# A change to a kernel

A Trainium2 kernel in raw Bass. Each change is traced through the code before it is run; then its result is given, and at the end why.

## The inputs

From the reference program:

~~~python
D_MODEL = 1024
BATCH = 1
SEQ = 1024
DEPTH = 1
DEC_BATCH = 8
DEC_SEQ = 4
PAST_LEN = 256
PAGE_SIZE = 128
H_A = 4
DK_A = 128
DV_A = 128
CONV_A = 4
DELTA_CHUNK = 64
QKV_A = 2 * H_A * DK_A + H_A * DV_A
H_B = 4
DH_B = 64
DV_B = 2 * DH_B
Q_BLOCK = 128
NUM_BUCKETS = 32
MAX_DISTANCE = 128
NEG_INF = -1e30
BRANCH_W = H_A * DV_A
D_FF = 2816
CONV_F = 3
EPS = 1e-6
SPLIT_SIZES = (QKV_A, H_A * DV_A, H_A, H_A, H_B * 2 * DH_B, H_B * 2 * DH_B, H_B * DV_B, D_MODEL, D_MODEL)
N_IN = QKV_A + H_A * DV_A + 2 * H_A + 2 * H_B * 2 * DH_B + H_B * DV_B + 2 * D_MODEL
kernel_name = 'hybrid_gdn_diffattn_convffn_step'
~~~

The reference program's inputs, by name, type and shape:

~~~text
x_prompt: float32 [1, 1024, 1024]
x_sample: float32 [8, 4, 1024]
cache_k: float32 [1, 20, 128, 4, 128]
cache_v: float32 [1, 20, 128, 4, 128]
state_delta: float32 [1, 8, 4, 128, 128]
state_conv_a: float32 [1, 8, 3, 1536]
state_conv_ffn: float32 [1, 8, 2, 5632]
page_table: int32 [8, 2]
rel_bias: float32 [32, 4]
norm_mix: float32 [1, 1024]
w_in: float32 [1, 1024, 5640]
conv_a: float32 [1, 4, 1536]
a_log: float32 [1, 4]
dt_bias: float32 [1, 4]
onorm_a: float32 [1, 128]
qnorm_b: float32 [1, 64]
knorm_b: float32 [1, 64]
lam_q1: float32 [1, 64]
lam_k1: float32 [1, 64]
lam_q2: float32 [1, 64]
lam_k2: float32 [1, 64]
subln_b: float32 [1, 128]
w_branch: float32 [1, 2, 512, 1024]
w_o: float32 [1, 1024, 1024]
norm_ffn: float32 [1, 1024]
w_up: float32 [1, 1024, 5632]
conv_f: float32 [1, 3, 5632]
conv_f_b: float32 [1, 5632]
w_down: float32 [1, 2816, 1024]
~~~

## The kernel

This version passes the check below. Parts that the changes do not touch are left out, as marked.

~~~python
import math
from contextlib import ExitStack
import numpy as np
import concourse.bass as bass
from concourse import mybir
F32 = mybir.dt.float32
F32R = mybir.dt.float32r
I32 = mybir.dt.int32
ALU = mybir.AluOpType
ACT = mybir.ActivationFunctionType
AX = mybir.AxisListType
P = 128
# ... lines 13 to 21 left out
H = 4
# ... lines 23 to 41 left out
LEVELS = 7
# ... lines 43 to 53 left out
def constants():
# ... lines 55 to 57 left out
    parts = {"ident": i == j, "ones": i >= 0 * j, "triu": i <= j, "neglow": -1.0 * (j < i)}
    for b in range(LEVELS):
        low = (i >> (b + 1) == j >> (b + 1)) & (i >> b & 1 == 1) & (j >> b & 1 == 0)
        parts[f"low{b}"], parts[f"up{b}"] = low, low.T
# ... lines 62 to 85 left out
class Links:
    def __init__(self, eng, sem, base=0):
        self.eng, self.sem, self.base, self.n = eng, sem, base, 0
    def __call__(self, ins):
        self.n += 1
        ins.then_inc(self.sem, 1)
        self.eng.wait_ge(self.sem, self.base + self.n)
# ... lines 93 to 98 left out
def over(ap, n):
    return ap.unsqueeze(2).to_broadcast([ap.shape[0], ap.shape[1], n])
def repeat(ap, n):
    return ap.unsqueeze(1).to_broadcast([ap.shape[0], n, ap.shape[1]])
def hd(ap, h=H):
    return ap.rearrange("p (h n) -> p h n", h=h)
def rsqrt(dve, link, out, x, work):
    link(dve.tensor_scalar(work.bitcast(I32), x.bitcast(I32), 1, None, ALU.logical_shift_right))
    link(dve.tensor_scalar(out.bitcast(I32), work.bitcast(I32), -1.0, RSQRT_MAGIC, ALU.mult, ALU.add))
# ... lines 108 to 153 left out
    def c(self, name, n=P):
        a, b = CONST_AT[name]
        return self.const[0:n, a:b]
def load_stage(k):
    nc, d = k.nc, k.d
    sb = k.area("ld", M_H, M_BIAS)
    with ExitStack() as ctx:
# ... lines 161 to 180 left out
        def _(act):
# ... lines 182 to 184 left out
            for buf, name in ((k.qw, "qnorm_b"), (k.kw, "knorm_b"), (k.alog, "a_log"), (k.dtb, "dt_bias")):
                act.dma_start(buf[:, :], d[name].partition_broadcast(P).rearrange("p a n -> p (a n)")).then_inc(small_in, 16)
# ... lines 187 to 194 left out
            for h in range(H):
                act.wait_ge(rows_done, h + 1)
                act.activation(rows[:, h, :], prow[h][:, 0:ML], ACT.Copy).then_inc(rows_sb, 1)
# ... lines 198 to 210 left out
            act.activation(k.sbias[:, :], p16[:, 0:PAST + QN], ACT.Copy).then_inc(b16_sb, 1)
        @block.vector
        def _(dve):
            link = Links(dve, steps)
# ... lines 215 to 240 left out
class Stream:
# ... lines 242 to 252 left out
    def high(self, act, u, i, kc, first):
# ... lines 254 to 256 left out
        act.activation(self.hi[u][:, 0:kc, :], self.raw[u][:, 0:kc, :], ACT.Copy).then_inc(self.hi_ready[u], 1)
    def low(self, dve, u, i, kc):
# ... lines 259 to 261 left out
    def multiply(self, pe, u, i, ps, actH, actL, kc):
        pe.wait_ge(self.lo_ready[u], i + 1)
        for b in range(NB):
            cols = slice(b * BW, (b + 1) * BW)
# ... lines 266 to 271 left out
    ins = pe.matmul(out, w[1], a[0], start=False, stop=stop)
    if stop and done is not None:
        ins.then_inc(done, 1)
def turn_stage(k):
    nc, d = k.nc, k.d
    with ExitStack() as ctx:
# ... lines 278 to 295 left out
        def _(pe):
            for t in range(PT + 1):
# ... lines 298 to 301 left out
                for c in range(KC):
                    ins = pe.transpose(pt[:, 2 * (t % 2) + c // 4, c % 4 * P:c % 4 * P + n], x[0:n, t % 2, c * P:c * P + P], k.c("ident", n)[:, 0:n])
# ... lines 304 to 312 left out
        def _(act):
            store(act, lambda o, i: act.activation(o, i, ACT.Copy), 0)
# ... lines 315 to 317 left out
def norm_stage(k, pre, xT, weight, hH, hL, sb, pad):
    nc = k.nc
    with ExitStack() as ctx:
        sem = lambda n: k.sem(f"{pre}_{n}")
        squared, summed, steps, rooted, scaled, high, low, low_pool, padded = (
            sem(n) for n in ("squared", "summed", "steps", "rooted", "scaled", "high", "low", "low_pool", "padded"))
# ... lines 324 to 329 left out
        def _(act):
# ... lines 331 to 336 left out
            for c in range(KC):
                act.wait_ge(scaled, c + 1)
                act.activation(hH[:, c, 0:T], sq[:, c % 2, :], ACT.Copy).then_inc(high, 1)
# ... lines 340 to 347 left out
        def _(pool):
            if pad:
                for buf in (hH, hL):
                    pool.memset(buf[:, :, T:TPAD].bitcast(F32), 0.0).then_inc(padded, 1)
# ... lines 352 to 355 left out
        def _(dve):
            link = Links(dve, steps)
# ... lines 358 to 361 left out
            def lower(c):
                dve.wait_ge(high, c + 1)
                dve.tensor_tensor(hL[:, c, 0:T], sq[:, 0, :], hH[:, c, 0:T].bitcast(F32), ALU.subtract).then_inc(low, 1)
            for c in range(KC):
                if c >= 2:
                    dve.wait_ge(*((low_pool, c // 2) if c % 2 else (low, c // 2)))
# ... lines 368 to 370 left out
def conv_proj_stage(k):
# ... lines 372 to 377 left out
    with ExitStack() as ctx:
# ... lines 379 to 384 left out
        saved, taps_in, taps_turned, taps_sb, zeroed, last_turned, last_sb, last_out, chain, pool_held = (
            sem(n) for n in ("saved", "taps_in", "taps_turned", "taps_sb", "zeroed", "last_turned", "last_sb", "last_out", "chain", "pool_held"))
# ... lines 387 to 431 left out
        def _(pe):
            pe.wait_ge(taps_in, 32)
            for c in range(CA):
                if c >= 2:
                    pe.wait_ge(taps_sb, c - 1)
                pe.transpose(pt[:, c % 2, 0:NH + TA], nat[:, c * P:(c + 1) * P], k.c("ident", NH + TA)[:, 0:NH + TA]).then_inc(taps_turned, 1)
# ... lines 438 to 444 left out
            for c in range(CA):
                if c >= 8:
                    pe.wait_ge(last_sb, 1)
                ins = pe.transpose(pt[0:LAST, c // 4 % 2, c % 4 * P:c % 4 * P + P], last[:, c, :], k.c("ident"))
# ... lines 449 to 451 left out
        def _(act):
            for u in range(2):
                w.high(act, u, 0, KC, True)
            def conv(i, first, final):
                for u in range(2):
# ... lines 457 to 461 left out
                    for b in range(NB):
                        lo, hi = b * BW, min(SEQ, (b + 1) * BW)
                        act.activation(raw[u][:, R + lo:R + hi], ps[u][:, b, 0:hi - lo], ACT.Copy)
                    act.activation(samp[u][:, :, R:R + QN], ps[u][:, NB - 1, BW - NS:BW].rearrange("p (s c) -> p s c", s=NSEQ),
                                   ACT.Copy).then_inc(evac_done[u], 1)
# ... lines 467 to 490 left out
        def _(dve):
            for u in range(2):
                dve.memset(raw[u][:, 0:R], 0.0).then_inc(zeroed, 1)
                w.low(dve, u, 0, KC)
# ... lines 495 to 499 left out
            def conv(i, first):
                link = Links(dve, chain, 2 * (TA + 1) * i)
                for u in range(2):
                    c = 2 * i + u
                    w.low(dve, u, i + 1, KC)
# ... lines 505 to 514 left out
            for u in range(2):
                w.low(dve, u, CPAIR + 1, KC)
# ... lines 517 to 519 left out
def gate_proj_stage(k):
    nc, d = k.nc, k.d
    with ExitStack() as ctx:
# ... lines 523 to 571 left out
        def _(dve):
            for u in range(2):
                w.low(dve, u, 0, KC)
            def step(i):
                for u in range(2):
                    w.low(dve, u, i, KC)
            with dve.Fori(1, KC) as i:
                step(i)
def gates_stage(k):
    nc, d = k.nc, k.d
    with ExitStack() as ctx:
# ... lines 583 to 597 left out
        def _(pe):
            pe.wait_ge(split, 2)
            for t in range(PT + 1):
                cols = slice(t * P, t * P + P)
# ... lines 602 to 614 left out
        def _(dve):
            link = Links(dve, steps)
# ... lines 617 to 622 left out
            link(dve.tensor_tensor(aa[:, :, :], ba[:, :, H:2 * H], repeat(k.dtb[:, :], PT + 1), ALU.add))
# ... lines 624 to 628 left out
            link(dve.tensor_tensor(mod[:, :, :], mod[:, :, :], repeat(k.alog[:, :], PT + 1), ALU.mult))
            link(dve.tensor_scalar(k.g[:, :, :], mod[:, :, :], -1.0, None, ALU.mult))
def delta_stage(k, sample):
# ... lines 632 to 636 left out
    HN = H * n
    tri, neglow = ("s_triu", "s_neglow") if sample else ("triu", "neglow")
    tot = "s_same" if sample else "ones"
    with ExitStack() as ctx:
        sem = lambda s: k.sem(f"{pre}_{s}")
        (staged, gb_staged, identity_set, raw_turned, sums_done, gp_ready, row_done, gc_done, negd_ready, kdx_ready, exps_done,
         masks_done, qk_scaled, kv_scaled, qk_turned, qkT_ready, qg_ready, kk_done, m_ready, a_ready, x_done,
         xs_ready, zu_done, zl_done, level_done, w_done, w_ready, v_done, v_ready, o_done, su_done, s_ready,
         osum_done, o_scaled, o_turned, out_ready, chain, pchain, achain, upd_done, state_in, state_out, held, pool_held) = (sem(s) for s in (
             "staged", "gb_staged", "identity_set", "raw_turned", "sums", "gp", "row", "gc", "negd", "kdx", "exps", "masks",
             "qk_scaled", "kv_scaled", "qk_turned", "qkT", "qg", "kk", "m", "a", "x", "xs", "zu", "zl", "level",
             "w", "w_ready", "v", "v_ready", "o", "su", "s", "osum", "o_scaled", "o_turned", "out", "chain",
# ... lines 649 to 663 left out
        m, aT, U, L, xs = (sb(s, [n, HN]) for s in ("m", "aT", "U", "L", "xs"))
        vn = sb("vn", [n, W])
        B = [k.ps(ctx, f"{pre}_b{i}") for i in range(8)]
# ... lines 667 to 676 left out
        ident = k.c("ident")
# ... lines 678 to 704 left out
        def _(pool):
            def tile(t, i, first):
# ... lines 707 to 713 left out
                for buf in (U, L):
                    pool.tensor_copy(hd(buf[:, :]), repeat(ident[0:n, 0:n], H)).then_inc(identity_set, 1)
                pool.wait_ge(exps_done, i + 1)
                link = Links(pool, pchain, 3 * i)
                if not first:
                    pool.wait_ge(m_ready, i)
                link(pool.tensor_tensor(hd(esl[:, :]), hd(es[:, :]), repeat(k.c(neglow, n), H), ALU.mult))
# ... lines 721 to 723 left out
                link(pool.tensor_tensor(hd(esu[:, :]), hd(es[:, :]), repeat(k.c(tri, n), H), ALU.mult))
# ... lines 725 to 731 left out
        def _(pe):
            if sample:
                pe.wait_ge(state_in, 16)
            def tile(t, i, first):
                pe.wait_ge(stage_in, 16 * i + 16)
                pe.wait_ge(gb_staged, 2 * i + 2)
                if not first:
                    pe.wait_ge(level_done, (2 * levels - 1) * i)
# ... lines 740 to 742 left out
                for c in range(CA):
                    ins = pe.transpose(B[c // H][0:n, c % H * P:c % H * P + P], stage[:, c, :], ident)
# ... lines 745 to 753 left out
                for h in range(H):
                    pe.transpose(B[5][:, h * n:h * n + n], qn[:, h * P:h * P + P], ident[0:n, 0:n])
                for h in range(H):
                    ins = pe.transpose(B[6][:, h * n:h * n + n], kn[:, h * P:h * P + P], ident[0:n, 0:n])
                ins.then_inc(qk_turned, 1)
                pe.wait_ge(qkT_ready, i + 1)
                for h in range(H):
                    s = slice(h * n, h * n + n)
                    pe.matmul(B[0][0:n, s], kT[:, s], kT[:, s], start=True, stop=True)
                for h in range(H):
                    s = slice(h * n, h * n + n)
# ... lines 765 to 768 left out
                for l in range(levels):
                    if l:
                        pe.wait_ge(level_done, (2 * levels - 1) * i + 2 * l)
                    if l == 1:
                        pe.wait_ge(a_ready, i + 1)
                    for h in range(H):
                        s = slice(h * n, h * n + n)
                        ins = pe.matmul(B[2][0:n, s], m[:, s], U[:, s] if l else ident[0:n, 0:n], start=True, stop=True)
                    ins.then_inc(x_done, 1)
                    if l:
                        pe.wait_ge(xs_ready, (levels - 1) * i + l)
                        for h in range(H):
                            s = slice(h * n, h * n + n)
                            ins = pe.matmul(B[0][0:n, s], L[:, s], xs[:, s], start=True, stop=True)
                        ins.then_inc(zu_done, 1)
                        if l < levels - 1:
                            for h in range(H):
                                s = slice(h * n, h * n + n)
                                ins = pe.matmul(B[1][0:n, s], xs[:, s], L[:, s], start=True, stop=True)
                            ins.then_inc(zl_done, 1)
                pe.wait_ge(level_done, (2 * levels - 1) * (i + 1))
                for h in range(H):
                    ins = pe.matmul(B[3][:, h * n:h * n + n], kbg[:, h * P:h * P + P], U[:, h * n:h * n + n], start=True, stop=True)
                ins.then_inc(w_done, 1)
                if not sample:
# ... lines 794 to 796 left out
                    else:
                        pe.wait_ge(chain, 1)
                    for h in range(H):
                        s = slice(h * P, h * P + P)
                        pe.matmul(B[4][:, s], U[:, s], vb[:, s], start=True, stop=False)
# ... lines 802 to 805 left out
                    for h in range(H):
                        s = slice(h * P, h * P + P)
# ... lines 808 to 810 left out
                    for h in range(H):
                        s = slice(h * P, h * P + P)
# ... lines 813 to 815 left out
                    for h in range(H):
                        s = slice(h * P, h * P + P)
                        ins = pe.transpose(B[7][:, s], on[:, s], ident)
                    ins.then_inc(o_turned, 1)
                else:
                    for h in range(H):
                        pe.matmul(B[7][:, h * n:h * n + n], vb[:, h * P:h * P + P], U[:, h * n:h * n + n], start=True, stop=True)
# ... lines 823 to 831 left out
                    for h in range(H):
                        ins = pe.transpose(B[3][0:n, h * P:h * P + P], vnT[:, h * n:h * n + n], ident)
# ... lines 834 to 850 left out
        def _(act):
            def tile(t, i, first):
                link = Links(act, achain, (2 * H + (0 if sample else H)) * i)
# ... lines 854 to 874 left out
                act.activation(qT[:, :], B[5][:, 0:HN], ACT.Copy)
                act.activation(kT[:, :], B[6][:, 0:HN], ACT.Copy).then_inc(qkT_ready, 1)
                for l in range(1, levels):
# ... lines 878 to 880 left out
                    act.activation(xs[:, :], B[2][0:n, 0:HN], ACT.Copy).then_inc(xs_ready, 1)
                act.wait_ge(w_done, i + 1)
                act.activation(wT[:, :], B[3][:, 0:HN], ACT.Copy).then_inc(w_ready, 1)
                if not sample:
                    act.wait_ge(v_done, i + 1)
                    act.activation(vn[:, :], B[4][:, :], ACT.Copy).then_inc(v_ready, 1)
# ... lines 887 to 892 left out
        def _(dve):
            pr = 0 if sample else 1
            if not sample:
                dve.memset(S[:, :, :], 0.0).then_inc(chain, 1)
            per_tile = [0]
            def tile(t, i, first):
                link = Links(dve, chain, pr + per_tile[0] * i)
                dve.wait_ge(gb_staged, 2 * i + 2)
                dve.tensor_tensor(hd(gp[:, :]), repeat(k.c(tri, n)[:, 0:n], H), over(gb[:, 0:H], n), ALU.mult)
                if sample:
                    dve.tensor_tensor(gm[:, :, :], over(k.c("s_seq", n), H), repeat(gb[:, 0:H], NSEQ), ALU.mult).then_inc(gp_ready, 1)
# ... lines 904 to 931 left out
                for l in range(levels):
                    up = repeat(k.c(f"up{l}", n)[:, 0:n].bitcast(I32), H)
                    low = repeat(k.c(f"low{l}", n)[:, 0:n].bitcast(I32), H)
                    if l == 0:
                        hold(dve, x_done, levels * i + 1, held)
                        dve.copy_predicated(hd(U[:, :]), up, hd(B[2][0:n, 0:HN])).then_inc(level_done, 1)
                        dve.copy_predicated(hd(L[:, :]), low, hd(m[:, :])).then_inc(level_done, 1)
                    else:
                        dve.wait_ge(level_done, (2 * levels - 1) * i + 2 * l)
                        hold(dve, zu_done, (levels - 1) * i + l, held)
                        dve.copy_predicated(hd(U[:, :]), up, hd(B[0][0:n, 0:HN])).then_inc(level_done, 1)
                        if l < levels - 1:
                            hold(dve, zl_done, (levels - 2) * i + l, held)
                            dve.copy_predicated(hd(L[:, :]), low, hd(B[1][0:n, 0:HN])).then_inc(level_done, 1)
                if not sample:
# ... lines 947 to 962 left out
                    per_tile[0] = link.n
# ... lines 964 to 970 left out
                for h in range(H):
                    ins = dve.tensor_tensor(hd(vm[:, h, :], NSEQ), repeat(vn[:, h * P:h * P + P], NSEQ), over(k.c("s_seq", n), DH), ALU.mult)
# ... lines 973 to 993 left out
def qkv_stage(k):
    nc, d = k.nc, k.d
    G = 2 * H
    with ExitStack() as ctx:
# ... lines 998 to 1036 left out
        def _(pe):
            def turn(j):
# ... lines 1039 to 1042 left out
                for h in range(H):
                    ins = pe.transpose(pt[j % 2][:, h * P:h * P + n], nrm[0:n, j % 2, h * P:h * P + P], k.c("ident", n)[:, 0:n])
                ins.then_inc(turned, 1)
            for g in range(3):
                for t in range(NT):
# ... lines 1048 to 1051 left out
                    cols = slice(t * P, t * P + P)
# ... lines 1053 to 1060 left out
        def _(act):
            def high(g):
# ... lines 1063 to 1065 left out
                for c in range(KC):
                    act.activation(wH[:, c, :], wb[:, c, :], ACT.Copy).then_inc(w_high, 1)
            high(0)
            for j in range(3 * NT):
# ... lines 1070 to 1073 left out
                if j < 2 * NT:
                    if j >= 2:
                        act.wait_ge(normed, j - 1)
                    act.activation(raw[0:n, j % 2, :], ps[j % 4][0:n, :], ACT.Copy).then_inc(copied, 1)
# ... lines 1078 to 1081 left out
                else:
                    act.activation(k.v[0:n, j % NT, :], ps[j % 4][0:n, :], ACT.Copy).then_inc(copied, 1)
        @block.vector
        def _(dve):
# ... lines 1086 to 1090 left out
            def low(g):
# ... lines 1092 to 1094 left out
            link = Links(dve, steps)
            low(0)
            for j in range(2 * NT):
                n = n_of(j % NT)
                if j % NT == NT - 1:
                    low(j // NT + 1)
# ... lines 1101 to 1112 left out
                dve.tensor_tensor(out, out, repeat(weight[0:n, :], G), ALU.mult).then_inc(normed, 1)
# ... lines 1114 to 1129 left out
def mixers_stage(k):
    nc, d = k.nc, k.d
    HN = H * P
# ... lines 1133 to 1140 left out
    with ExitStack() as ctx:
        sem = lambda s: k.sem(f"dp_{s}")
        (staged, stage_in, gb_staged, identity_set, raw_turned, sums_done, gp_ready, gc_done, gc_read, row_done, negd_ready, exps_done,
         masks_done, qk_scaled, kv_scaled, qk_turned, qkT_ready, qg_ready, kk_done, m_ready, a_ready, x_done,
         xs_ready, zu_done, zl_done, level_done, w_done, w_ready, v_done, v_ready, o_done, su_done, s_ready,
         osum_done, o_scaled, o_turned, out_ready, chain, pchain, achain, state_out, held, pool_held) = (sem(s) for s in (
             "staged", "stage_in", "gb_staged", "identity_set", "raw_turned", "sums", "gp", "gc", "gc_read", "row", "negd", "exps",
             "masks", "qk_scaled", "kv_scaled", "qk_turned", "qkT", "qg", "kk", "m", "a", "x", "xs", "zu", "zl", "level",
             "w", "w_ready", "v", "v_ready", "o", "su", "s", "osum", "o_scaled", "o_turned", "out", "chain",
             "pchain", "achain", "state_out", "held", "pool_held"))
        atsem = lambda s: k.sem(f"at_{s}")
        (at_staged, scored, maxed, exped, weighed, turned, moved, summed, o_saved, squared, o_normed, ob_turned,
         ob_ready, ob_out, at_chain, at_held) = (atsem(s) for s in (
             "staged", "scored", "maxed", "exped", "weighed", "turned", "moved", "summed", "o_saved", "squared",
             "o_normed", "ob_turned", "ob_ready", "ob_out", "chain", "held"))
# ... lines 1156 to 1166 left out
        m, aT, U, L, xs = (sb(s, [P, HN]) for s in ("m", "aT", "U", "L", "xs"))
# ... lines 1168 to 1170 left out
        B = [k.ps(ctx, f"dp_b{i}") for i in range(4)]
# ... lines 1172 to 1175 left out
        sob, rob, workb = (sb(s, [P, PT]) for s in ("sob", "rob", "workb"))
        sb = k.area("at", M_OB, M_BIAS)
        E = [sb(f"e{n}", [P, SEQ]) for n in range(2)]
        pr = sb("pr", [P, 2, SEQ])
        obn = pr[:, 0, :].rearrange("p (i n) -> p i n", n=DH)
        ps = k.ps(ctx, "at_ps", 2)[:, :, :].rearrange("p a n -> p (a n)")
        pt, po = (k.ps(ctx, s) for s in ("at_pt", "at_po"))
        ident = k.c("ident")
        block = ctx.enter_context(nc.Block())
        def srow(i, n):
            nk = (i + 1) * P
            return ps[:, n * 512:n * 512 + nk] if nk <= 512 else ps[:, 0:nk]
        def halves(eng, tile, beside, begin=None):
            def body(h, first):
                if begin:
                    begin(h, first)
                for n in range(TPH):
                    def side(s):
                        q = n * STEPS + s
                        if q < len(attn):
                            beside(h, first, q)
                    tile(h * TPH + n, first and n == 0, side)
# ... lines 1198 to 1203 stand in the diff
            def stage_load(t, first, side):
                if not first:
                    hold(sp, raw_turned, t, staged)
                sp.dma_start(stage[:, :, :], rows[:, :, cols(t)]).then_inc(stage_in, 16)
            halves(sp, stage_load, None)
            sp.wait_ge(s_ready, PT)
            sp.dma_start(d["delta_prompt"].rearrange("a b h p n -> p (a b h) n"), S[:, :, :]).then_inc(state_out, 16)
            sp.wait_ge(state_out, 16)
        @block.gpsimd
        def _(pool):
            def tile(t, first, side):
                if not first:
                    pool.wait_ge(kv_scaled, t)
                    hold(pool, gc_done, t, pool_held)
                pool.tensor_copy(gb[:, 0:H], flat(k.g[:, at(t), :])).then_inc(gb_staged, 1)
                pool.tensor_copy(gb[:, H:2 * H], flat(k.beta[:, at(t), :])).then_inc(gb_staged, 1)
                if not first:
                    hold(pool, v_done, t, pool_held)
                for buf in (U, L):
                    pool.tensor_copy(hd(buf[:, :]), repeat(ident, H)).then_inc(identity_set, 1)
                pool.wait_ge(exps_done, t + 1)
                link = Links(pool, pchain, 3 * t)
                if not first:
                    pool.wait_ge(m_ready, t)
                link(pool.tensor_tensor(hd(esl[:, :]), hd(es[:, :]), repeat(k.c("neglow"), H), ALU.mult))
# ... lines 1229 to 1231 left out
                link(pool.tensor_tensor(hd(esu[:, :]), hd(es[:, :]), repeat(k.c("triu"), H), ALU.mult))
# ... lines 1233 to 1244 left out
        def _(pe):
            def beside(h, first, q):
                kind, *w = attn[q]
                if kind == "scores":
# ... lines 1249 to 1255 left out
                    rows = slice(64 * n, 64 * n + 64)
                    nk, out = (i + 1) * P, srow(i, n)
                    for b in range(0, nk, 512):
# ... lines 1259 to 1261 left out
                        for c in near:
                            ins = pe.matmul(out[:, c * P:c * P + P], ident, flat(k.bias[:, at(h), (c - i + 1) * P:(c - i + 2) * P]),
                                            start=False, stop=(c == near[-1]))
                    ins.then_inc(scored, 1)
                elif kind == "turn":
# ... lines 1267 to 1273 left out
                    for c in range(4 * n, min(4 * n + 4, i + 1)):
                        ins = pe.transpose(pt[:, (c - 4 * n) * P:(c - 4 * n + 1) * P], pr[:, i % 2, c * P:c * P + P], ident)
# ... lines 1276 to 1287 left out
                elif kind == "out":
# ... lines 1289 to 1294 left out
                    for i in range(4):
                        ins = pe.transpose(pt[:, i * P:i * P + P], obn[:, 4 * g + i, :], ident)
                    ins.then_inc(ob_turned, 1)
            def tile(t, first, side):
                LV = LEVELS
# ... lines 1300 to 1307 left out
                for c in range(CA):
                    ins = pe.transpose(B[c // H][:, c % H * P:c % H * P + P], stage[:, c, :], ident)
                ins.then_inc(raw_turned, 1)
                side(0)
                pe.wait_ge(gc_read, t + 1)
                pe.wait_ge(gp_ready, t + 1)
                pe.matmul(B[3][:, 0:HN], k.c("ones"), gp[:, :], start=True, stop=True).then_inc(row_done, 1)
                side(1)
                pe.wait_ge(qk_scaled, t + 1)
                for b, nat in enumerate((qn, kn)):
                    for h in range(H):
                        ins = pe.transpose(B[b][:, h * P:h * P + P], nat[:, h * P:h * P + P], ident)
                ins.then_inc(qk_turned, 1)
                side(2)
                pe.wait_ge(qkT_ready, t + 1)
                for b, right in enumerate((kT, qT)):
                    for h in range(H):
                        s = slice(h * P, h * P + P)
                        ins = pe.matmul(B[b][:, s], kT[:, s], right[:, s], start=True, stop=True)
                ins.then_inc(kk_done, 1)
                side(3)
                pe.wait_ge(m_ready, t + 1)
# ... lines 1330 to 1353 stand in the diff
                for h in range(H):
                    ins = pe.matmul(B[3][:, h * P:h * P + P], kbg[:, h * P:h * P + P], U[:, h * P:h * P + P], start=True, stop=True)
                ins.then_inc(w_done, 1)
                side(17)
                pe.wait_ge(w_ready, t + 1)
# ... lines 1359 to 1365 stand in the diff
                    ins = pe.matmul(B[0][:, s], wT[:, s], S[:, h, :], start=False, stop=True)
                ins.then_inc(v_done, 1)
                side(18)
                pe.wait_ge(v_ready, t + 1)
                pe.wait_ge(qg_ready, t + 1)
                for h in range(H):
                    s = slice(h * P, h * P + P)
                    pe.matmul(B[1][:, s], qgT[:, s], S[:, h, :], start=True, stop=False)
                    ins = pe.matmul(B[1][:, s], aT[:, s], vn[:, s], start=False, stop=True)
                ins.then_inc(o_done, 1)
                for h in range(H):
                    s = slice(h * P, h * P + P)
                    ins = pe.matmul(B[2][:, s], kd[:, s], vn[:, s], start=True, stop=True)
                ins.then_inc(su_done, 1)
                side(19)
                pe.wait_ge(o_scaled, t + 1)
                for h in range(H):
                    s = slice(h * P, h * P + P)
                    ins = pe.transpose(B[3][:, s], on[:, s], ident)
                ins.then_inc(o_turned, 1)
                side(20)
            halves(pe, tile, beside)
        @block.scalar
        def _(act):
            def beside(h, first, q):
# ... lines 1391 to 1400 left out
                if kind == "turn":
# ... lines 1402 to 1407 left out
                    act.activation(prT[:, G % 2, 0:wide], pt[:, 0:wide], ACT.Copy).then_inc(moved, 1)
# ... lines 1409 to 1417 left out
            def tile(t, first, side):
                LV = LEVELS
                link = Links(act, achain, 3 * H * t)
                act.wait_ge(raw_turned, t + 1)
                if not first:
                    act.wait_ge(kv_scaled, t)
                for h in range(2 * H):
                    link(act.activation(junk[:, 0, :], B[h // H][:, h % H * P:h % H * P + P], ACT.Square, accum_out=ss[:, h:h + 1]))
                act.sem_inc(sums_done, 1)
                act.wait_ge(gc_read, t + 1)
                if not first:
                    act.wait_ge(s_ready, t)
                act.activation(eg[:, :], gcs[:, 0:H], ACT.Exp)
                act.activation(egl[:, :], gcs[:, H:2 * H], ACT.Exp)
                side(0)
                act.wait_ge(negd_ready, t + 1)
                if not first:
                    act.wait_ge(masks_done, t)
                    act.wait_ge(qg_ready, t)
                act.activation(es[:, :], negd[:, :], ACT.Exp)
                act.activation(ekd[:, :], kdx[:, :], ACT.Exp)
                act.activation(er[:, :], B[3][:, 0:HN], ACT.Exp).then_inc(exps_done, 1)
                side(1)
                act.wait_ge(qk_turned, t + 1)
                act.activation(qT[:, :], B[0][:, 0:HN], ACT.Copy)
                act.activation(kT[:, :], B[1][:, 0:HN], ACT.Copy).then_inc(qkT_ready, 1)
# ... lines 1444 to 1454 stand in the diff
                act.activation(wT[:, :], B[3][:, 0:HN], ACT.Copy).then_inc(w_ready, 1)
                side(17)
                act.wait_ge(v_done, t + 1)
                act.activation(vn[:, :], B[0][:, :], ACT.Copy).then_inc(v_ready, 1)
                side(18)
                act.wait_ge(o_done, t + 1)
                for h in range(H):
                    link(act.activation(junk[:, 0, :], B[1][:, h * P:h * P + P], ACT.Square, accum_out=so[:, h:h + 1]))
                act.sem_inc(osum_done, 1)
                side(19)
                side(20)
            halves(act, tile, beside)
            act.wait_ge(ob_out, 16 * H)
# ... lines 1468 to 1473 stand in the diff
                head_link[0] = Links(dve, at_chain, per_head[0] * h)
            def beside(h, first, q):
                link = head_link[0]
                kind, *w = attn[q]
                before, *wb = attn[q - 1] if q else ("idle",)
                before2, *wb2 = attn[q - 2] if q > 1 else ("idle",)
                if kind == "scores":
                    i, n = w
                    dve.wait_ge(scored, 2 * PT * h + 2 * i + n + 1)
                    if n == 0 and (i or not first):
                        dve.wait_ge(exped, 2 * PT * h + 2 * i)
                    link(dve.tensor_reduce(mx[:, n:n + 1], srow(i, n), AX.X, ALU.max))
                    link(dve.tensor_scalar(nmx[:, n:n + 1], mx[:, n:n + 1], -0.125, None, ALU.mult))
                    dve.sem_inc(maxed, 1)
                if before2 == "scores" and wb2[1] == 1:
                    i = wb2[0]
                    nk = (i + 1) * P
                    dve.wait_ge(exped, 2 * PT * h + 2 * i + 2)
                    link(dve.reciprocal(rs[:, :], sums[:, :]))
                    link(dve.scalar_tensor_tensor(rs[:, 1:2], rs[:, 1:2], -1.0, k.lam[:, :], ALU.mult, ALU.mult))
                    if not first or i >= 2:
                        dve.wait_ge(turned, NG * h + (first_group[i - 2] + ngroups[i - 2] if i >= 2 else 0))
                    if not first and i == 0:
                        dve.wait_ge(ob_turned, 2 * h)
                    link(dve.tensor_scalar(pr[:, i % 2, 0:nk], E[0][:, 0:nk], rs[:, 0:1], None, ALU.mult))
                    link(dve.scalar_tensor_tensor(pr[:, i % 2, 0:nk], E[1][:, 0:nk], rs[:, 1:2], pr[:, i % 2, 0:nk], ALU.mult, ALU.add))
                    dve.sem_inc(weighed, 1)
                if before == "values":
                    i = wb[0]
                    dve.wait_ge(summed, PT * h + i + 1)
                    if not first and i == 0:
                        dve.wait_ge(ob_out, 16 * h)
                    dve.tensor_copy(o[:, i, :], po[:, 0:DH]).then_inc(o_saved, 1)
                if kind == "norm":
                    dve.wait_ge(squared, PT * (h + 1))
                    link(dve.tensor_scalar(sob[:, :], sob[:, :], 1.0 / DH, EPS, ALU.mult, ALU.add))
                    rsqrt(dve, link, rob[:, :], sob[:, :], workb[:, :])
                    dve.wait_ge(turned, NG * (h + 1))
                    link(dve.tensor_tensor(obn[:, :, :], o[:, :, :], over(rob[:, :], DH), ALU.mult))
                    dve.sem_inc(o_normed, 1)
                if kind == "out":
                    g = w[0]
                    dve.wait_ge(ob_turned, 2 * h + g + 1)
                    link(dve.tensor_scalar(flat(o[:, 4 * g:4 * g + 4, :]), pt[:, :], k.subln[:, 0:1], None, ALU.mult))
                    dve.sem_inc(ob_ready, 1)
# ... lines 1519 to 1525 stand in the diff
                link(dve.tensor_copy(gcs[:, :], B[3][:, 0:2 * H]))
                dve.sem_inc(gc_read, 1)
                link(dve.tensor_tensor(kdx[:, :], gcs[:, H:2 * H], gcs[:, 0:H], ALU.subtract))
                side(0)
                dve.wait_ge(row_done, t + 1)
                link(dve.tensor_tensor(hd(negd[:, :]), hd(B[3][:, 0:HN]), over(gcs[:, 0:H], P), ALU.subtract))
                link(dve.scalar_tensor_tensor(negd[:, :], negd[:, :], -1.0, negd[:, :], ALU.mult, ALU.min))
                dve.sem_inc(negd_ready, 1)
                dve.wait_ge(sums_done, t + 1)
                link(dve.tensor_scalar(ss[:, :], ss[:, :], EPS, None, ALU.add))
                rsqrt(dve, link, r[:, :], ss[:, :], work[:, :])
                link(dve.tensor_scalar(r[:, 0:H], r[:, 0:H], DH ** -0.5, None, ALU.mult))
                link(dve.tensor_tensor(hd(qn[:, :]), hd(B[0][:, :]), over(r[:, 0:H], P), ALU.mult))
                link(dve.tensor_tensor(hd(kn[:, :]), hd(B[1][:, :]), over(r[:, H:2 * H], P), ALU.mult))
                dve.sem_inc(qk_scaled, 1)
                link(dve.tensor_tensor(hd(vb[:, :]), hd(B[2][:, :]), over(gb[:, H:2 * H], P), ALU.mult))
                side(1)
                dve.wait_ge(exps_done, t + 1)
                link(dve.scalar_tensor_tensor(nbe[:, :], gb[:, H:2 * H], -1.0, eg[:, :], ALU.mult, ALU.mult))
                link(dve.tensor_tensor(hd(kbg[:, :]), hd(kn[:, :]), over(nbe[:, :], P), ALU.mult))
                link(dve.tensor_tensor(hd(kd[:, :]), hd(kn[:, :]), over(ekd[:, :], P), ALU.mult))
                dve.sem_inc(kv_scaled, 1)
                side(2)
                dve.wait_ge(kk_done, t + 1)
                dve.wait_ge(masks_done, t + 1)
                dve.tensor_tensor(m[:, :], B[0][:, 0:HN], esl[:, :], ALU.mult).then_inc(m_ready, 1)
                dve.tensor_tensor(aT[:, :], B[1][:, 0:HN], esu[:, :], ALU.mult).then_inc(a_ready, 1)
                side(3)
# ... lines 1554 to 1574 stand in the diff
                dve.wait_ge(o_done, t + 1)
                link(dve.tensor_tensor(S[:, :, :], S[:, :, :], over(egl[:, :], DH), ALU.mult))
                dve.wait_ge(su_done, t + 1)
                link(dve.tensor_tensor(S[:, :, :], S[:, :, :], hd(B[2][:, :]), ALU.add))
                dve.sem_inc(s_ready, 1)
                dve.wait_ge(osum_done, t + 1)
                link(dve.tensor_scalar(so[:, :], so[:, :], 1.0 / DH, EPS, ALU.mult, ALU.add))
                rsqrt(dve, link, ro[:, :], so[:, :], worko[:, :])
                link(dve.tensor_tensor(hd(on[:, :]), hd(B[1][:, :]), over(ro[:, :], P), ALU.mult))
                dve.sem_inc(o_scaled, 1)
                side(19)
                dve.wait_ge(o_turned, t + 1)
                link(dve.tensor_scalar(on[:, :], B[3][:, :], k.onorm[:, 0:1], None, ALU.mult))
                link(dve.tensor_tensor(hd(on[:, :]), hd(on[:, :]), k.zT[:, :, cols(t)], ALU.mult))
                link(dve.tensor_copy(k.oaH[:, :, cols(t)], hd(on[:, :])))
                link(dve.tensor_tensor(k.oaL[:, :, cols(t)], hd(on[:, :]), k.oaH[:, :, cols(t)].bitcast(F32), ALU.subtract))
                dve.sem_inc(out_ready, 1)
                side(20)
                per_tile[0] = link.n
            halves(dve, tile, beside, begin)
def decode_stage(k):
    nc, d = k.nc, k.d
    NK = PAST + NS
    RG = 2
    with ExitStack() as ctx:
# ... lines 1600 to 1607 left out
        table = sb("table", [1, NSEQ * PAGES], I32)
# ... lines 1609 to 1644 left out
        def _(pe):
            ident = k.c("ident")
            def turn(j):
# ... lines 1648 to 1650 left out
                for h in range(H):
                    ins = pe.transpose(pk[j % 2][:, h * P:h * P + P], kpg[:, j % 4, h * P:h * P + P], ident)
# ... lines 1653 to 1672 left out
            for r in range(RG):
                for g in range(PAGES):
                    pe.transpose(prow[r][:, g * P:g * P + P], sc[:, g, r * P:r * P + P], ident)
                pe.transpose(prow[r][:, PAST:NK], scn[:, r * P:r * P + P], ident[0:NS, 0:NS]).then_inc(row_turned, 1)
            pe.wait_ge(weighed, 1)
            for r in range(RG):
                for g in range(PAGES):
                    pe.transpose(psc[:, g * 256 + r * P:g * 256 + r * P + P], X[:, r, g * P:g * P + P], ident)
                ins = pe.transpose(psn[0:NS, r * P:r * P + P], X[:, r, PAST:NK], ident)
# ... lines 1682 to 1694 left out
        def _(act):
            for j in range(NPG):
# ... lines 1697 to 1699 left out
                act.activation(kpT[:, j % 2, :], pk[j % 2][:, :], ACT.Copy).then_inc(k_moved, 1)
# ... lines 1701 to 1705 left out
        def _(dve):
            link = Links(dve, steps)
            dve.memset(Q[:, :, :, :, :], 0.0).then_inc(q_set, 1)
            dve.wait_ge(q_set, 1)
            for m in range(2):
                rows = slice(64 * m, 64 * m + 64)
# ... lines 1712 to 1715 left out
            for r in range(RG):
                cross = k.c("s_cross")[:, r * NSEQ:(r + 1) * NSEQ]
                link(dve.tensor_tensor(bnew[:, r, :, :], repeat(k.sbias[:, PAST:PAST + QN], NSEQ), over(cross, QN), ALU.add))
# ... lines 1719 to 1752 left out
def mix_stage(k):
    nc, d = k.nc, k.d
    with ExitStack() as ctx:
# ... lines 1756 to 1759 left out
        added, high, low = (sem(s) for s in ("added", "high", "low"))
# ... lines 1761 to 1791 left out
        def _(act):
            for u in range(2):
                w.high(act, u, 0, H, True)
            def step(i, first, final):
# ... lines 1796 to 1799 left out
                act.activation(flat(k.mH[:, at(i), :]), mixed[0][:, :], ACT.Copy).then_inc(high, 1)
            loop3(act, KC, step)
        @block.vector
        def _(dve):
            for u in range(2):
                w.low(dve, u, 0, H)
            banks = lambda ap: ap.rearrange("p (b n) -> p b n", b=NB)
            def step(i, first, final):
                for u in range(2):
                    dve.wait_ge(proj_done[u], i + 1)
                    dve.wait_ge(gate_in[u], 16 * i + 16)
                    if u == 0 and not first:
                        dve.wait_ge(low, i)
# ... lines 1813 to 1815 left out
                    if not final:
                        w.low(dve, u, i + 1, H)
# ... lines 1818 to 1821 left out
                dve.tensor_tensor(flat(k.mL[:, at(i), :]), mixed[0][:, :], flat(k.mH[:, at(i), :]).bitcast(F32), ALU.subtract).then_inc(low, 1)
            loop3(dve, KC, step)
def out_proj_stage(k):
    nc, d = k.nc, k.d
    with ExitStack() as ctx:
# ... lines 1827 to 1858 left out
        def _(dve):
            for u in range(2):
                w.low(dve, u, 0, KC)
            dve.wait_ge(x_in, 16)
            def step(i, first, final):
                for u in range(2):
                    dve.wait_ge(proj_done[u], i + 1)
                    if not final:
                        w.low(dve, u, i + 1, KC)
# ... lines 1868 to 1870 left out
def ffn_stage(k):
# ... lines 1872 to 1880 left out
    with ExitStack() as ctx:
# ... lines 1882 to 1887 left out
        saved, taps_turned, taps_sb, last_turned, last_sb, zeroed, chain, silu_done, made, high, u_done, pool_held, dve_held = (
            sem(n) for n in ("saved", "taps_turned", "taps_sb", "last_turned", "last_sb", "zeroed", "chain", "silu", "made", "high",
# ... lines 1890 to 1915 left out
        def rest(eng, part, up, body):
            c, n, i = part
            steps, base = (n, i) if up else (ND, i + n)
# ... lines 1919 to 1923 left out
        def kc_next(part, up, final):
            if not final:
                return KC if up else part[1]
            return part[1] if up else KC
        @block.sync
        def _(sp):
            for q in range(NQ):
                if q >= 2:
                    sp.wait_ge(taps_turned, q - 1)
                c = slice(q * 512, (q + 1) * 512)
# ... lines 1934 to 1951 left out
            for q in range(NQ):
                sp.wait_ge(last_sb, q + 1)
                c = slice(q * 512, (q + 1) * 512)
# ... lines 1955 to 1959 left out
        def _(pe):
            for q in range(NQ):
# ... lines 1962 to 1964 left out
                for c in range(4):
                    ins = pe.transpose(pt[:, q % 2, c * P:c * P + NR], nat[:, q % 2, c * P:(c + 1) * P], k.c("ident", NR)[:, 0:NR])
                ins.then_inc(taps_turned, 1)
            for part in parts:
                c0, n, i0 = part
                def up(j, i, first, final):
# ... lines 1971 to 1978 left out
                rest(pe, part, True, up)
                pe.wait_ge(u_done, 4 * (c0 + n))
                rest(pe, part, False, down)
            for q in range(NQ):
# ... lines 1983 to 1986 left out
                for c in range(4):
                    ins = pe.transpose(pt[0:LAST, q % 2, c * P:c * P + P], last[:, 4 * q + c, :], k.c("ident"))
                ins.then_inc(last_turned, 1)
        @block.scalar
        def _(act):
            for u in range(2):
                w.high(act, u, 0, KC, True)
            for part in parts:
                c0, n, i0 = part
                def up(j, i, first, final):
                    for u in range(2):
# ... lines 1998 to 2002 left out
                        for b in range(NB):
                            lo, hi = b * BW, min(SEQ, (b + 1) * BW)
                            act.activation(raw[u][:, R + lo:R + hi], ps[u][:, b, 0:hi - lo], ACT.Copy)
                        act.activation(samp[u][:, :, R:R + QN], ps[u][:, NB - 1, BW - NS:BW].rearrange("p (s c) -> p s c", s=NSEQ),
                                       ACT.Copy).then_inc(evac_done[u], 1)
# ... lines 2008 to 2010 left out
                    act.activation(flat(uH[:, at(j), 0:SEQ]), acc[0][:, 0:SEQ], ACT.Copy)
                    act.activation(uH[:, at(j), SEQ:T].rearrange("p a (s c) -> p (a s) c", s=NSEQ), samp_out[0][:, :, 0:QN],
                                   ACT.Copy).then_inc(high, 1)
# ... lines 2014 to 2018 left out
                rest(act, part, True, up)
# ... lines 2020 to 2033 left out
        def _(dve):
            for u in range(2):
                dve.memset(raw[u][:, 0:R], 0.0).then_inc(zeroed, 1)
                w.low(dve, u, 0, KC)
# ... lines 2038 to 2045 left out
            for part in parts:
                c0, n, i0 = part
                def up(j, i, first, final):
                    link = Links(dve, chain, (j + c0) * per[0])
                    for u in range(2):
                        c = j + (c0 + u * CF)
                        w.low(dve, u, i + 1, kc_next(part, True, final))
# ... lines 2053 to 2067 left out
                    low = lambda o, a, b: dve.tensor_tensor(o, a, b.bitcast(F32), ALU.subtract).then_inc(u_done, 2)
                    low(flat(uL[:, at(j), 0:SEQ]), acc[0][:, 0:SEQ], flat(uH[:, at(j), 0:SEQ]))
                    tail = lambda buf: buf[:, at(j), SEQ:T].rearrange("p a (s c) -> p (a s) c", s=NSEQ)
                    low(tail(uL), samp_out[0][:, :, 0:QN], tail(uH))
                    per[0] = link.n
                def down(j, i, first, final):
                    for u in range(2):
                        if not final or part is not parts[-1]:
                            w.low(dve, u, i + 1, kc_next(part, False, final))
# ... lines 2077 to 2079 left out
                rest(dve, part, True, up)
# ... lines 2081 to 2086 left out
def out_stage(k):
    nc, d = k.nc, k.d
    with ExitStack() as ctx:
# ... lines 2090 to 2104 left out
        def _(pe):
            for t in range(PT + 1):
# ... lines 2107 to 2109 left out
                for c in range(KC):
                    ins = pe.transpose(pt[0:n, 2 * (t % 2) + c // 4, c % 4 * P:c % 4 * P + P], k.x1T[:, c, t * P:t * P + n], k.c("ident"))
# ... lines 2112 to 2122 left out
        def _(act):
            copy_out(act, lambda o, i: act.activation(o, i, ACT.Copy), 0)
# ... lines 2125 to 2194 left out
~~~

## The check

Each version is built for the chip and then run in the instruction-level simulator with its race detector on. The run must end, and the outputs must be finite and agree with the reference within bounds. A version can fail by a data race, a semaphore race, a deadlock, NaN or inf, wrong values, a read of memory that it has not written, or a refusal by the build. The simulator fills memory that was never written with NaN and refuses most reads of bytes that still belong to an earlier tile.

## Change 1, to the kernel above

~~~diff
--- before.py
+++ after.py
@@ -1198,6 +1198,16 @@
             loop(eng, H, body)
         def cols(t):
             return at(t * P, P)
+        HP = P // 2
+        def side_of(buf, h, l, odd):
+            return buf[:, h * P:h * P + P].rearrange("p (b two w) -> p b two w", two=2, w=1 << l)[:, :, odd, :]
+        def sides(buf, l, odd):
+            return buf[:, :].rearrange("p (h b two w) -> p h b two w", h=H, two=2, w=1 << l)[:, :, :, odd, :]
+        def packed(bank, l):
+            return bank[:, 0:H * HP].rearrange("p (h b w) -> p h b w", h=H, w=1 << l)
+        def mask(name, l, odd):
+            a = side_of(k.c(name).bitcast(I32), 0, l, odd)
+            return a.unsqueeze(1).to_broadcast([P, H, HP >> l, 1 << l])
         @block.sync
         def _(sp):
             rows = k.qkvT_dram.rearrange("c p n -> p c n")
@@ -1330,24 +1340,23 @@
                 pe.wait_ge(kv_scaled, t + 1)
                 for l in range(LV):
                     if l:
-                        pe.wait_ge(level_done, (2 * LV - 1) * t + 2 * l)
+                        pe.wait_ge(level_done, (2 * LV - 1) * t + 2 * l - 1)
                     if l == 1:
                         pe.wait_ge(a_ready, t + 1)
                     for h in range(H):
-                        s = slice(h * P, h * P + P)
-                        ins = pe.matmul(B[2][:, s], m[:, s], U[:, s] if l else ident, start=True, stop=True)
+                        right = side_of(U, h, l, 1) if l else side_of(ident, 0, 0, 1)
+                        ins = pe.matmul(B[2][:, h * HP:h * HP + HP], m[:, h * P:h * P + P], right, start=True, stop=True)
                     ins.then_inc(x_done, 1)
                     side(4 if l == 0 else 3 + 2 * l)
                     if l:
-                        pe.wait_ge(xs_ready, (LV - 1) * t + l)
+                        pe.wait_ge(level_done, (2 * LV - 1) * t + 2 * l)
+                        pe.wait_ge(xs_ready, (LV - 1) * t + l + 1)
                         for h in range(H):
-                            s = slice(h * P, h * P + P)
-                            ins = pe.matmul(B[0][:, s], L[:, s], xs[:, s], start=True, stop=True)
+                            ins = pe.matmul(B[0][:, h * HP:h * HP + HP], L[:, h * P:h * P + P], side_of(xs, h, l, 1), start=True, stop=True)
                         ins.then_inc(zu_done, 1)
                         if l < LV - 1:
                             for h in range(H):
-                                s = slice(h * P, h * P + P)
-                                ins = pe.matmul(B[1][:, s], xs[:, s], L[:, s], start=True, stop=True)
+                                ins = pe.matmul(B[1][:, h * HP:h * HP + HP], xs[:, h * P:h * P + P], side_of(L, h, l, 0), start=True, stop=True)
                             ins.then_inc(zl_done, 1)
                         side(4 + 2 * l)
                 pe.wait_ge(level_done, (2 * LV - 1) * (t + 1))
@@ -1359,7 +1368,7 @@
                 if not first:
                     pe.wait_ge(s_ready, t)
                 else:
-                    pe.wait_ge(chain, 1)
+                    pe.wait_ge(chain, 2)
                 for h in range(H):
                     s = slice(h * P, h * P + P)
                     pe.matmul(B[0][:, s], U[:, s], vb[:, s], start=True, stop=False)
@@ -1444,11 +1453,13 @@
                 side(2)
                 side(3)
                 side(4)
+                if first:
+                    act.wait_ge(chain, 2)
                 for l in range(1, LV):
                     act.wait_ge(x_done, LV * t + l + 1)
                     if l >= 2:
                         act.wait_ge(zl_done, (LV - 2) * t + l - 1)
-                    act.activation(xs[:, :], B[2][:, 0:HN], ACT.Copy).then_inc(xs_ready, 1)
+                    act.activation(sides(xs, l, 1), packed(B[2], l), ACT.Copy).then_inc(xs_ready, 1)
                     side(3 + 2 * l)
                     side(4 + 2 * l)
                 act.wait_ge(w_done, t + 1)
@@ -1468,6 +1479,7 @@
         @block.vector
         def _(dve):
             dve.memset(S[:, :, :], 0.0).then_inc(chain, 1)
+            dve.memset(xs[:, :], 0.0).then_inc(chain, 1)
             per_tile, per_head = [0], [0]
             head_link = [None]
             def begin(h, first):
@@ -1519,7 +1531,7 @@
                 per_head[0] = link.n
             def tile(t, first, side):
                 LV = LEVELS
-                link = Links(dve, chain, 1 + per_tile[0] * t)
+                link = Links(dve, chain, 2 + per_tile[0] * t)
                 dve.wait_ge(gb_staged, 2 * t + 2)
                 dve.tensor_tensor(hd(gp[:, :]), repeat(k.c("triu"), H), over(gb[:, 0:H], P), ALU.mult).then_inc(gp_ready, 1)
                 dve.wait_ge(gc_done, t + 1)
@@ -1554,21 +1566,21 @@
                 dve.wait_ge(m_ready, t + 1)
                 dve.wait_ge(identity_set, 2 * t + 2)
                 for l in range(LV):
-                    up = repeat(k.c(f"up{l}").bitcast(I32), H)
-                    low = repeat(k.c(f"low{l}").bitcast(I32), H)
+                    up = mask(f"up{l}", l, 1)
+                    low = mask(f"low{l}", l, 0)
                     if l == 0:
                         hold(dve, x_done, LV * t + 1, held)
-                        dve.copy_predicated(hd(U[:, :]), up, hd(B[2][:, 0:HN])).then_inc(level_done, 1)
-                        dve.copy_predicated(hd(L[:, :]), low, hd(m[:, :])).then_inc(level_done, 1)
+                        dve.copy_predicated(sides(U, l, 1), up, packed(B[2], l)).then_inc(level_done, 1)
+                        dve.copy_predicated(sides(L, l, 0), low, sides(m, l, 0)).then_inc(level_done, 1)
                         side(4)
                     else:
                         side(3 + 2 * l)
                         dve.wait_ge(level_done, (2 * LV - 1) * t + 2 * l)
                         hold(dve, zu_done, (LV - 1) * t + l, held)
-                        dve.copy_predicated(hd(U[:, :]), up, hd(B[0][:, 0:HN])).then_inc(level_done, 1)
+                        dve.copy_predicated(sides(U, l, 1), up, packed(B[0], l)).then_inc(level_done, 1)
                         if l < LV - 1:
                             hold(dve, zl_done, (LV - 2) * t + l, held)
-                            dve.copy_predicated(hd(L[:, :]), low, hd(B[1][:, 0:HN])).then_inc(level_done, 1)
+                            dve.copy_predicated(sides(L, l, 0), low, packed(B[1], l)).then_inc(level_done, 1)
                         side(4 + 2 * l)
                 side(17)
                 side(18)
~~~

### Trace

1. The diff, in order.
 - Hunk 1 adds `HP = 64` and the view helpers `side_of`, `sides`, `packed`, `mask`. No instruction is added.
 - Hunk 2 (tensor queue, level loop): the first `level_done` wait drops from `2 * l` to `2 * l - 1`. The products into B[2], B[0] and B[1] are cut to 64 columns per head. A second `level_done` wait is added, and the `xs_ready` wait goes from `+ l` to `+ l + 1`.
 - Hunk 3: `pe.wait_ge(chain, 1)` becomes 2 on the first tile.
 - Hunk 4 (scalar queue): a `chain` wait on the first tile, and the xs copy writes only the odd blocks of `xs` from packed B[2].
 - Hunk 5 (vector queue): `dve.memset(xs[:, :], 0.0)` with an increment of `chain`.
 - Hunk 6: the `Links` base goes from 1 to 2.
 - Hunk 7 (vector queue): masks, U, L, m, B[0], B[1] and B[2] go through the new views in `copy_predicated`.

2. Shapes of the helpers. At l=0, `side_of(buf, h, 0, 1)` splits 128 columns into b=64, two=2, w=1 and keeps [128, 64, 1]. At l=3 it gives [128, 8, 8], and at l=6 [128, 1, 64]. All hold 64 elements. `sides` gives [128, 4, 64>>l, 1<<l], and `packed` cuts 256 columns into the same shape. `mask` broadcasts over heads to [128, 4, 64>>l, 1<<l]. The shapes agree at every level. Each has a partition dim and three free dims, which fits the 4-D layout that the Trainium skill's page on SBUF describes. All start at partition 0.

3. Are the right columns chosen? `low{b}` is true where bit b of i is 1 and bit b of j is 0, and `up{b}` is its transpose, so `up` columns j have bit l set. With blocks of width 2^l, odd=1 is exactly the columns whose bit l is 1, and odd=0 those with bit l clear. U takes odd columns under `up`, L takes even columns under `low`. Nothing outside those columns was ever replaced, so the halving drops no update.

4. Do the packed products hold those columns? B[2] head h, columns 64h to 64h+63, is m times the odd columns of U, in order (b, w). `packed` reads (h, b, w) in that order. The copy `act.activation(sides(xs, l, 1), packed(B[2], l), ACT.Copy)` scatters them back into odd positions. The B[0] product uses the odd columns of xs, and B[1] uses all of `xs[:, h * P:h * P + P]` as stationary operand against the even columns of L.

5. B[1] reads the even columns of xs too. Who writes them? At l=1 they come from the new memset; later they hold copies of earlier levels or zeros. As the stationary operand, xs column i gives output row i. Rows with bit l clear are excluded by `low{l}`, so their values never reach L. Finite content suffices, and the memset supplies it. The access is harmless provided the memset is ordered first.

6. Is the memset ordered? The vector queue issues S then xs, each adding 1 to `chain`. The scalar queue has `if first: act.wait_ge(chain, 2)` before its xs copies. Later `Links` increments begin at base 2, so `chain` at 2 needs both memsets provided the vector increments land in queue order. The skill states ACT and DVE queues are strict FIFO. The tensor queue's read of xs goes through `xs_ready`, which follows. No fault is visible here.

7. The lowered wait `level_done >= 13t + 2l - 1`. In a tile the vector queue adds 2 per level for l=0 to 5 and 1 at l=6, so 13 in all. The U update of level l-1 is increment 2(l-1)+1 = 2l-1. At l=1 that is 1, at l=3 it is 5, at l=6 it is 11. The first product reads U and overwrites B[2]; at l=1 B[2] was read by the U update that increment 1 closes. L is read only after the second wait, 13t + 2l, which counts the L update of level l-1. This rearrangement is sound by itself.

8. The `xs_ready` wait. The producer is the scalar loop `for l in range(1, LV):` with one `.then_inc(xs_ready, 1)` per trip, six per tile; no other printed line in this stage increments it. So in tile t level l produces value 6t + l. The tensor queue now has `pe.wait_ge(xs_ready, (LV - 1) * t + l + 1)`, one more than the copy of its own level. Can that value arrive in time?

9. By hand, t=0. l=0: the tensor queue issues four products and `x_done` becomes 1. The vector queue updates U and L, and `level_done` becomes 2. l=1: the tensor queue passes `level_done >= 1` and, given `aT`, `a_ready >= 1`; it issues four products and `x_done` becomes 2. It then passes `level_done >= 2` and waits for `xs_ready >= 2`.

10. The scalar queue, same moment. Trip l=1: `act.wait_ge(x_done, LV * t + l + 1)` is 2, met. The copy runs and `xs_ready` becomes 1. Trip l=2: `x_done >= 3` is required, and then `zl_done >= 1`. The third `x_done` comes only from the tensor queue's l=2 products, and the first `zl_done` from its l=1 products onto B[1]; both stand after the wait on `xs_ready >= 2`. The second increment of `xs_ready` therefore needs the tensor queue to pass a wait for that same increment.

11. Can another engine break the cycle? The vector queue at l=1 sits in `hold(dve, zu_done, (LV - 1) * t + l, held)`, waiting for `zu_done` 1, which the tensor queue also issues after the stuck wait. The `side(...)` work is the attention stream on the same in-order queues; none of its printed lines touches `xs_ready`. An unseen extra increment is not plausible either: the earlier wait `+ l` matched exactly one increment per level. No queue can move.

12. Remaining places. At l=6 the wait would be for 7 where tile 0 yields only 6, so the last level is unreachable as well. `pe.wait_ge(chain, 2)` on the first tile needs both memsets and is met long before. The `Links` base of 2 matches the two memset increments.

13. Does anything come earlier? The new vector operands keep one PSUM input with 4-byte elements, B[0] to B[2] stay within 256 columns of one bank, and every matmul output is 64 columns. The memset's dtype for `xs` comes from the left-out `sb`, so nothing is held against it. No race is seen in the first tile before level 1. The cycle is certain on every schedule: the forecast is that the run stops in tile 0 at level 1, with the tensor queue waiting for `xs_ready` 2, the scalar queue for `x_done` 3 and the vector queue for `zu_done` 1.

Verdict before the run: it deadlocks (chance of passing: 2 in 100).

### Result

The version deadlocked.

~~~text
DeadlockException: Deadlock detected!
simulate(): machine quiescent with 40 timeline(s) still parked — deadlock:
  Core 0: PE waits for ACT, ACT waits for PE.
  The program has branches, so an instruction said to be still to come may never run.
  Core 0: PE is stuck at I-4057 (Matmult, kernel.py:1355): dp_xs (Sem122) is 1 and must be >= 2. ACT I-5345 (Activation, kernel.py:1462) would add 1, but comes 1 instruction after I-5344, w
~~~

## Trying a fix

Steps 8 to 10 found this. The message has PE stuck at the Matmult of line 1355 with `dp_xs` at 1 where 2 is needed; that is `xs_ready` in tile 0 at level 1. ACT's line 1462 would add the next one, but waits for PE; the message is cut there. The wait must return to `+ l`, the count of its own level's copy.

~~~diff
--- before.py
+++ after.py
@@ -1351,5 +1351,5 @@
                     if l:
                         pe.wait_ge(level_done, (2 * LV - 1) * t + 2 * l)
-                        pe.wait_ge(xs_ready, (LV - 1) * t + l + 1)
+                        pe.wait_ge(xs_ready, (LV - 1) * t + l)
                         for h in range(H):
                             ins = pe.matmul(B[0][:, h * HP:h * HP + HP], L[:, h * P:h * P + P], side_of(xs, h, l, 1), start=True, stop=True)
~~~

Level l's copy is increment 6t + l of `xs_ready`, so PE can pass after it and issue the products that raise `zu_done`, `zl_done` and the next `x_done`. The 13 increments of `level_done` per tile still match both PE waits, and `chain` starts at 2 everywhere printed. The remaining risk is a fault the deadlock hid: the build already accepted the strided views, but a race over U, xs or `chain`, or a wrong column, would show only now. Chance of passing: 88 in 100.

The patched version passed the check.

The pass shows that tile 0 gets past level 1 and that the outputs agree; the patched version was not run on a chip. The patch cures the fault and gives up no part of the change: the packed products, the `xs` memset and the lowered `level_done` wait stay, though no run tested any of these alone. It adds no order beyond each level's own copy. The matching wait in `delta_stage` already reads `+ l`.

## Why change 1 failed

The deciding rule comes from the code: the increment that a wait demands must not itself depend on passing that wait. Before the change `pe.wait_ge(xs_ready, (LV - 1) * t + l)` kept to it by naming the copy of its own level. A chip would hang too, since the code alone closes the cycle, and the Trainium skill's page on debugging hangs lists unsatisfiable semaphore waits as a usual cause.

The trace in hindsight. Steps 8 to 10 decided it, and they hold. Step 3 leaves out that `low{b}` also requires i and j to agree above bit b, which does not change the columns chosen. Step 5's account of level 1 holds for tile 0 only: in later tiles the even columns other than 0 and 1 hold copies from the tile before, which are finite too. Step 13 gives every new vector update one PSUM input, but the L update at l=0 reads `m` and has none, so the limit of one is still kept. Step 11 guessed, from the earlier `+ l`, that no left-out line adds to `xs_ready`; the stop and the patched version's pass support it. The printed part of the message does not show its vector wait on `zu_done`, and the scalar wait on `x_done` 3 in step 13 is likely only. The patched version runs the helpers, the `xs` memset, the `chain` counts and the lowered `level_done` wait of steps 2 to 7, and it passed the simulator. Step 12's missing seventh increment at l=6 was never reached in a run.

To carry over. When a change rewrites a semaphore threshold inside a level loop, count the increments issued up to that level and check that the increment demanded does not need an instruction queued behind the wait itself.
